# A change to a kernel

A Trainium2 kernel in Tile for eight cores. Each change is traced through the code before it is run; then its result is given, and at the end why.

## The inputs

From the reference program:

~~~python
D_MODEL = 1024
BATCH = 1
SEQ = 512
DEPTH = 1
D_MIX = D_MODEL
D_NSA = D_MIX // 2
D_CONV = D_MIX - D_NSA
HEAD_DIM = 64
N_HEADS = D_NSA // HEAD_DIM
N_KV = 2
REP = N_HEADS // N_KV
KV_W = N_KV * HEAD_DIM
N_GATES = 3 * N_HEADS
D_IN = D_NSA + 6 * KV_W + N_GATES + 3 * D_CONV
L_CMP = 32
S_CMP = 16
L_SLC = 64
N_SEL = 16
WINDOW = 512
Q_BLOCK = 128
CMP_HIDDEN = 256
CONV_W = 3
D_FF = 2816
N_BUCKETS = 32
MAX_DIST = 128
RMS_EPS = 1e-6
NEG = -1e30
FORCE_BONUS = 1e4
kernel_name = "hybrid_nsa_shortconv_convffn_block"
_drawn_inputs = setup_float32
def setup_float32(seed: int = 0) -> dict:
    key = jax.random.key(0)
    ks = jax.random.split(key, 20)
    def nrm(k, shape, scale):
        return jax.random.normal(k, shape, jnp.float32) * scale
    return {
        'x': nrm(ks[0], (BATCH, SEQ, D_MODEL), 1.0),
        'norm_mix_pre': 1.0 + nrm(ks[1], (DEPTH, D_MODEL), 0.05),
        'norm_mix_post': 1.0 + nrm(ks[2], (DEPTH, D_MODEL), 0.05),
        'norm_ffn_pre': 1.0 + nrm(ks[3], (DEPTH, D_MODEL), 0.05),
        'norm_ffn_post': 1.0 + nrm(ks[4], (DEPTH, D_MODEL), 0.05),
        'w_in': nrm(ks[5], (DEPTH, D_MODEL, D_IN), D_MODEL ** -0.5),
        'pe_cmp_k': nrm(ks[6], (DEPTH, L_CMP, HEAD_DIM), 0.5),
        'pe_cmp_v': nrm(ks[7], (DEPTH, L_CMP, HEAD_DIM), 0.5),
        'w_cmp_k1': nrm(ks[8], (DEPTH, L_CMP * HEAD_DIM, CMP_HIDDEN), (L_CMP * HEAD_DIM) ** -0.5),
        'w_cmp_k2': nrm(ks[9], (DEPTH, CMP_HIDDEN, HEAD_DIM), CMP_HIDDEN ** -0.5),
        'w_cmp_v1': nrm(ks[10], (DEPTH, L_CMP * HEAD_DIM, CMP_HIDDEN), (L_CMP * HEAD_DIM) ** -0.5),
        'w_cmp_v2': nrm(ks[11], (DEPTH, CMP_HIDDEN, HEAD_DIM), CMP_HIDDEN ** -0.5),
        'rel_bias': nrm(ks[12], (N_HEADS, N_BUCKETS), 0.5),
        'conv_mix_w': nrm(ks[13], (DEPTH, CONV_W, D_CONV), CONV_W ** -0.5),
        'w_out': nrm(ks[14], (DEPTH, D_MIX, D_MODEL), D_MIX ** -0.5),
        'w_ffn_up': nrm(ks[15], (DEPTH, D_MODEL, 2 * D_FF), D_MODEL ** -0.5),
        'ffn_conv_w': nrm(ks[16], (DEPTH, CONV_W, 2 * D_FF), CONV_W ** -0.5),
        'w_ffn_down': nrm(ks[17], (DEPTH, D_FF, D_MODEL), D_FF ** -0.5),
    }
def setup_float32(seed=0):
    import zlib
    import numpy as np
    out = dict(_drawn_inputs(seed))
    spreads = {}
    factors = {'pe_cmp_k': 3.597}
    for name, (base, spread) in spreads.items():
        noise = np.random.default_rng([zlib.crc32(name.encode()), seed]).standard_normal(out[name].shape)
        drawn = base * np.exp(spread * noise) if base else spread * noise
        out[name] = jnp.asarray(drawn.astype(out[name].dtype))
    for name, factor in factors.items():
        out[name] = (out[name] * factor).astype(out[name].dtype)
    return out
def setup_inputs():
    return {k: jnp.asarray(v).astype(jnp.bfloat16) for k, v in setup_float32(0).items()}
~~~

## The kernel

This version passes the check below. Parts that the changes do not touch are left out, as marked.

~~~python
import math
import ml_dtypes
import numpy as np
from concourse import bass, mybir
from concourse.libnrt import PhysicalAddress
from concourse.replica_groups import logical_to_physical_core_id
BF = mybir.dt.bfloat16
F32 = mybir.dt.float32
ACT = mybir.ActivationFunctionType
ALU = mybir.AluOpType
AX = mybir.AxisListType.X
GROUPS = [list(range(8))]
NEG = -1e30
EPS = 1e-6
NE = 992
NL = 383
D_FF = 2816
QUART = D_FF // 4
NT = 6
def input_shard_spec():
    every = ("core_a", "core_b", "hbm")
    return {
        "rel_bias": (every, None),
        "w_cmp_k1": (None, ("core_b", "hbm"), None),
        "w_cmp_v1": (None, ("core_b", "hbm"), None),
        "pe_cmp_k": (None, ("core_b", "hbm"), None),
        "pe_cmp_v": (None, ("core_b", "hbm"), None),
        "w_ffn_down": (None, ("core_b", "hbm"), None),
        "conv_mix_w": (None, None, every),
    }
def bucket(dist):
    d = np.maximum(dist, 0)
    df = np.maximum(d, 1).astype(np.float64)
    large = 16 + (np.log(df / 16) / math.log(128 / 16) * 16 + 1e-9).astype(np.int64)
    return np.where(d < 16, d, np.minimum(large, 31))
def one_hot_rows():
    dist = np.concatenate([np.arange(NE) - 511, 255 - np.arange(NL)])
    rows = np.zeros((33, NE + NL), np.float32)
    ok = dist >= 0
    rows[bucket(dist), np.arange(dist.size)] = 1.0
    rows[31, :] -= 1.0
    rows[:, ~ok] = 0.0
    rows[32, ~ok] = 1.0
    return rows
def bc(ap, dim, n):
    ap = ap.unsqueeze(dim)
    shape = list(ap.shape)
    shape[dim] = n
    return ap.broadcast_to(shape)
def kernel(tc, ins, outs):
    nc = tc.nc
    V, A, G, T, SP = nc.vector, nc.scalar, nc.gpsimd, nc.tensor, nc.sync
# ... lines 53 to 70 left out
    ):
        def bank(dtype=F32, cols=512, name="bk"):
            return ps.tile([128, cols], dtype, name=name, tag="b", bufs=4)
        def bank_e(dtype=F32, cols=512, name="be"):
            return ps.tile([128, cols], dtype, name=name, tag="e", bufs=4)
        def bank_d(dtype=F32, cols=512, name="bd"):
            return ps.tile([128, cols], dtype, name=name, tag="e", bufs=4)
        x_in = ins["x"]
        xt = [sb.tile([128, 1024], BF, name=f"xt{i}") for i in range(4)]
        cst = sb.tile([128, 385], BF, name="cst")
# ... lines 81 to 83 left out
        oh = sb.tile([33, NE + NL], BF, name="oh")
        gv = sb.tile([35, 128], BF, name="gv")
        tabc = sb.tile([33, 1], BF, name="tabc")
        pe_sb = sb.tile([8, 128], BF, name="pe_sb")
        mk = sb.tile([128, 16], BF, name="mk")
# ... lines 89 to 98 left out
        q4 = pid % 4
        w_in = ins["w_in"]
        wf = sb.tile([128, 8, 4, 128], BF, name="wf")
        wt = sb.tile([128, 8, 141], BF, name="wt")
        V.memset(wt[:, :, 64:65], 0.0)
        w1 = sb.tile([128, 8, 256], BF, name="w1")
        w2 = sb.tile([128, 2, 2, 64], BF, name="w2")
        def cols(c0, n):
            return w_in[0, :, bass.ds(c0, n)].rearrange("(k p) c -> p k c", p=128)
        kvo = grp * 64
        for gi, c0 in ((1, 768), (0, 512)):
# ... lines 110 to 113 left out
        for h, c0 in ((0, 896), (1, 1152)):
# ... lines 115 to 123 left out
        xo = sb.tile([68, 1024], BF, name="xo")
        gb = sb.tile([128, 256], BF, name="gb")
        wo = sb.tile([128, 8, 1024], BF, name="wo")
        wov = ins["w_out"][0].rearrange("(s r p) c -> s p r c", s=2, p=64)
        fcw = sb.tile([3, 2, QUART], BF, name="fcw")
        wup = sb.tile([128, 8, 2, QUART], BF, name="wup")
        wdn = sb.tile([128, NT, 1024], BF, name="wdn")
        wd = ins["w_ffn_down"][0]
        def behind(one, after):
            tc.add_manual_dep(
                one.ins,
                after.ins.name,
                mybir.DependencyInfo(mybir.DependencyClass.Sync, mybir.DependencyReason.DATA),
                reason="bulk loads give way to exchanges",
            )
        own = grp * 8 + q4
        def cmp_loads(after):
            first = SP.dma_start(w1[0:64], ins["w_cmp_k1"][0].rearrange("(l d) h -> d l h", d=64))
            behind(first, after)
            SP.dma_start(w1[64:128], ins["w_cmp_v1"][0].rearrange("(l d) h -> d l h", d=64))
        def more_loads(after):
            first = SP.dma_start(wf[:, :, 3, 0:64], cols(pid * 64 + 2328, 64))
            behind(first, after)
            SP.dma_start(wf[:, :, 3, 64:128], cols(pid * 64 + 1816, 64))
            SP.dma_start(w2[:, 0], ins["w_cmp_k2"][0].rearrange("(r p) d -> p r d", p=128))
            SP.dma_start(w2[:, 1], ins["w_cmp_v2"][0].rearrange("(r p) d -> p r d", p=128))
            SP.dma_start(xo[2:34, :], x_in[0, bass.ds(own * 32, 32), :])
            SP.dma_start(xo[0:2, :], x_in[0, bass.ds(((own + 15) % 16) * 32 + 30, 2), :])
            SP.dma_start(xo[34:68, :], x_in[0, bass.ds(own * 32 + 126, 34), :])
            for cq in range(4):
                SP.dma_start(gb[32 * cq : 32 * cq + 32, :], ins["norm_ffn_post"][0:1, 256 * cq : 256 * cq + 256].broadcast_to([32, 256]))
            bulk = []
            def bulk_dma(dst, src):
                one = SP.dma_start(dst, src)
                if len(bulk) >= 3:
                    behind(one, bulk[-3])
                    bulk.append(one)
            for r in range(0, 8, 2):
                for h in range(2):
                    bulk_dma(wo[64 * h : 64 * h + 64, r : r + 2], wov[h][:, r : r + 2])
            for s in range(2):
                SP.dma_start(fcw[:, s], ins["ffn_conv_w"][0, :, bass.ds(q4 * QUART + s * D_FF, QUART)])
            for a, b in ((0, 352), (352, 704)):
                for s in range(2):
                    for k in (0, 4):
                        bulk_dma(
                            wup[:, k : k + 4, s, a:b],
                            ins["w_ffn_up"][0, k * 128 : k * 128 + 512, bass.ds(q4 * QUART + (s * D_FF + a), b - a)].rearrange(
                                "(k p) c -> p k c", p=128
                            ),
                        )
        gT = sb.tile([128, 28], F32, name="gT")
        onesd = sb.tile([128, 128], BF, name="onesd")
        V.memset(onesd[:], 1.0 / 1024.0)
        wrm = sb.tile([128, 512], BF, name="wrm")
        V.memset(wrm[:], 0.0)
        def warm(n):
            p_w = bank_d(name="p_w")
            for _ in range(n):
                T.matmul(p_w[:], onesd[:], wrm[:], start=True, stop=True)
        epst = sb.tile([128, 1], F32, name="epst")
        V.memset(epst[:], EPS)
        epst8 = sb.tile([1, 8], F32, name="epst8")
        V.memset(epst8[:], EPS)
        tiny = sb.tile([1, 8], F32, name="tiny")
        def rsqrt(dst, ms, scale=1.0):
            A.activation(dst, ms, ACT.Ln, bias=epst[:], scale=scale)
            A.activation(dst, dst, ACT.Exp, scale=-0.5)
        QA = sb.tile([128, 3, 512], BF, name="QA")
        KA = sb.tile([128, 2, 512], BF, name="KA")
        KC = sb.tile([128, 31], BF, name="KC")
        VA = sb.tile([128, 4, 129], BF, name="VA")
        VC = sb.tile([31, 65], BF, name="VC")
        z = sb.tile([128, 516], BF, name="z")
        b_g = sb.tile([128, 514], BF, name="b_g")
# ... lines 199 to 208 left out
        xg = sb.tile([128, 8, 512], BF, name="xg")
        ss = sb.tile([128, 4], F32, name="ss")
        rs = sb.tile([128, 4], F32, name="rs")
        p_xs = {}
        def x_turn(i):
            for hf in range(2):
                p_x = (bank_e if hf else bank)(BF, 1024, "p_x")
                for k in range(4):
                    T.transpose(p_x[:, k * 128 : k * 128 + 128], xt[i][:, (hf * 4 + k) * 128 : (hf * 4 + k) * 128 + 128], ident)
                p_xs[i, hf] = p_x
        def x_square(i):
            junk = wk.tile([128, 1024], BF, name="junk")
            A.activation(junk[:], xt[i][:], ACT.Square, accum_out=ss[:, i : i + 1])
# ... lines 222 to 234 left out
        junk = wk.tile([128, 1024], BF, name="junk")
# ... lines 236 to 239 left out
        for i in range(4):
            x_turn(i)
            x_evac(i, 0)
            x_evac(i, 1)
        def to_quad(cc, pieces):
            for arm in tc.SwitchCoreId([mybir.EngineType.Pool], n=128):
                me = arm.logical % 8
                base = arm.logical - me % 4
                for moves, sem in pieces:
                    sends = []
                    w = 4 // len(moves)
                    for m in range(4):
                        pa = PhysicalAddress.from_phys(logical_to_physical_core_id(base + m), node_id=arm.node_id_4)
                        for j, (src, dst) in enumerate(moves):
                            sends.append(
                                bass.RemoteDMATransfer(
                                    dma_engine_mask=((1 << w) - 1) << (4 * m + w * j),
                                    srcs=[src],
                                    dsts=[bass.Dst(dst(me % 4), rid=pa.rid, pnc=pa.pnc, write_sem=sem.sem)],
                                )
                            )
                    cc.remote_dma_fused(sends)
        mine = bass.ds(q4 * 128, 128)
        ownA = sb.tile([128, 128], BF, name="ownA")
        ownK = sb.tile([128, 128], BF, name="ownK")
        ownV = sb.tile([128, 141], BF, name="ownV")
        allA = sb.tile([128, 4, 128], BF, name="allA")
        allK = sb.tile([128, 4, 128], BF, name="allK")
        allV = sb.tile([128, 4, 141], BF, name="allV")
        lr_sb = sb.tile([1, NE + NL], BF, name="lr_sb")
        for c0 in range(0, NE + NL, 512):
            n = min(512, NE + NL - c0)
            p_l = bank_d(name="p_l")
            T.matmul(p_l[0:1, 0:n], tabc[:], oh[:, c0 : c0 + n], start=True, stop=True)
            A.copy(lr_sb[:, c0 : c0 + n], p_l[0:1, 0:n])
        rsqrt(rs[:], ss[:], 1.0 / 1024.0)
        dg = sb.tile([128, 4, 128], BF, name="dg")
        V.tensor_tensor(dg[:], bc(ident, 1, 4), bc(rs[:], 2, 128), ALU.mult)
        G.memset(QA[64:128], 0.0)
        R = sb.tile([128, 512], BF, name="R")
        def project(gi):
            p = bank(name="p_g")
            for k in range(8):
                T.matmul(p[:], wf[:, k, gi, :], xg[:, k, :], start=(k == 0), stop=(k == 7))
            return p
        W = sb.tile([128, 256], BF, name="W")
        WcT = sb.tile([31, 512], BF, name="WcT")
        lap = lr_sb[:]
        pst = lap.ap[0][0]
        A.dma_start(W[:], bass.AP(lap.tensor, lap.offset + NE, [[pst, 1], [1, 128], [1, 256]]))
        A.dma_start(WcT[:], bass.AP(lap.tensor, lap.offset, [[pst, 1], [16, 31], [1, 512]]))
        for gi, kv in ((1, ownK), (0, ownA)):
            p = bank_e(name="p_kv")
            for k in range(8):
                T.matmul(p[:, 0:128], wf[:, k, gi, :], xg[:, k, mine], start=(k == 0), stop=(k == 7))
            one = V.tensor_copy(kv[:], p[:, 0:128])
        cmp_loads(one)
        p_R = bank_d(name="p_R")
        T.matmul(p_R[:], onesd[:], dg[:].rearrange("p i t -> p (i t)"), start=True, stop=True)
        A.activation(R[:], p_R[:], ACT.Copy, scale=1024.0)
        pq = project(2)
        p = bank_e(name="p_kv")
        for k in range(8):
            T.matmul(p[:, 0:141], xg[:, k, mine], wt[:, k, :], start=(k == 0), stop=(k == 7))
        more_loads(A.copy(ownV[:], p[:, 0:141]))
        V.scalar_tensor_tensor(QA[0:64, 0, :], pq[0:64, :], 0.125, R[0:64, :], ALU.mult, ALU.mult)
        with tc.collective(replica_groups=GROUPS, shared_outs=[allA[:], allK[:], allV[:]], sems=2, stream="kv") as cc:
            to_quad(
                cc,
                [
                    ([(ownK[:], lambda m: allK[:, m]), (ownA[:], lambda m: allA[:, m])], cc.sems[0]),
                    ([(ownV[:], lambda m: allV[:, m])], cc.sems[1]),
                ],
            )
            cc.wait_inc(cc.sems[0], 16, acquire=[allA[:], allK[:]])
            cc.wait_inc(cc.sems[1], 16, acquire=[allV[:]])
        p_pe = bank_d(BF, 1024, "p_pe")
        T.transpose(p_pe[:, 0:8], pe_sb[:], cst[0:8, 0:8])
        peT = sb.tile([128, 8], BF, name="peT")
        A.copy(peT[:], p_pe[:, 0:8])
        p_g2 = bank_d(BF, 1024, "p_g2")
        T.transpose(p_g2[:, 0:27], gv[0:27, :], cst[0:27, 0:27])
        A.copy(gT[:, 8:27], p_g2[:, 8:27])
        gTb = sb.tile([128, 8], BF, name="gTb")
        A.copy(gTb[:], p_g2[:, 16:24])
        g12 = sb.tile([128, 8], F32, name="g12")
        G.tensor_tensor(g12[:], gT[:, 8:16], gT[:, 16:24], ALU.mult)
        cwd = sb.tile([128, 3, 64], BF, name="cwd")
        for j in range(3):
            G.tensor_scalar(cwd[64:128, j, :], cst[64:128, 64:128], gT[64:128, 24 + j : 25 + j], None, ALU.mult)
        mx = sb.tile([128, 4, 3], BF, name="mx")
        def scores(a):
            p_a = {}
            for i in range(4):
                n = 128 * (i + 1)
                if i != 1:
                    p_s = bank(name="p_s")
                o_ap = p_s[:, 128 : 128 + n] if i == 1 else p_s[:, 0:n]
                p_a[i] = o_ap
                T.matmul(o_ap, QA[:, a, i * 128 : i * 128 + 128], KA[:, a, 0:n], start=True, stop=False)
                w0 = 0 if i else 128
                T.matmul(o_ap[:, n - 256 + w0 : n], flip, W[:, w0:256], start=False, stop=True)
            for i in range(4):
                V.reduce_max(mx[:, i, a : a + 1], p_a[i], AX)
        def keys(a):
            lo = slice(64 * a, 64 * a + 64)
            V.tensor_tensor(KA[0:64, a, :], allK[lo].rearrange("p m t -> p (m t)"), R[lo, :], ALU.mult)
        keys(0)
        scores(0)
        kvc = sb.tile([128, 520], BF, name="kvc")
        V.tensor_tensor(kvc[:, 0:512], allA[:].rearrange("p m t -> p (m t)"), R[:], ALU.mult)
        kvp = sb.tile([128, 8, 31], BF, name="kvp")
        V.tensor_tensor(
            kvp[:],
            kvc[:, bass.ds(q4 * 8, 496)].rearrange("p (n l) -> p l n", l=16)[:, 0:8, :],
            bc(peT[:], 2, 31),
            ALU.add,
        )
        keys(1)
        V.tensor_copy(QA[0:64, 1, :], QA[0:64, 0, :])
        G.tensor_copy(QA[0:64, 2, :], QA[0:64, 0, :])
        hq = sb.tile([128, 4, 4, 31], BF, name="hq")
        hs = sb.tile([128, 4, 31], BF, name="hs")
        for s in range(2):
            for hc in range(2):
                p_h = bank_d(name="p_h")
                for l in range(8):
                    T.matmul(
                        p_h[:, 0:31],
                        w1[64 * s : 64 * s + 64, l, hc * 128 : hc * 128 + 128],
                        kvp[64 * s : 64 * s + 64, l, :],
                        start=(l == 0),
                        stop=(l == 7),
                    )
                A.copy(hs[:, 2 * s + hc, :], p_h[:, 0:31])
        with tc.collective(replica_groups=GROUPS, shared_outs=[hq[:]], sems=1, stream="cmp") as cc:
            to_quad(cc, [([(hs[:], lambda m: hq[:, m])], cc.sems[0])])
            cc.wait_inc(cc.sems[0], 16, acquire=[hq[:]])
        V.tensor_tensor(b_g[64:128, 2:514], pq[64:128, :], R[64:128, :], ALU.mult)
        px = project(3)
        x_t = sb.tile([128, 512], BF, name="x_t")
        A.copy(x_t[64:128, :], px[0:64, :])
        c_g = sb.tile([128, 512], BF, name="c_g")
        A.copy(c_g[64:128, :], px[64:128, :])
        R2 = sb.tile([128, 512], BF, name="R2")
        G.tensor_tensor(R2[64:128], R[64:128], R[64:128], ALU.mult)
        G.tensor_tensor(c_g[64:128, :], c_g[64:128, :], R2[64:128, :], ALU.mult)
        G.tensor_tensor(z[64:128, 4:516], c_g[64:128, :], x_t[64:128, :], ALU.mult)
        xTo = sb.tile([128, 8, 68], BF, name="xTo")
        xg2 = sb.tile([128, 8, 68], BF, name="xg2")
        sqx = sb.tile([128, 8, 68], BF, name="sqx")
        msx = sb.tile([128, 68], F32, name="msx")
        twod = sb.tile([128, 128], BF, name="twod")
        G.memset(twod[:], 2.0 / 1024.0)
        mkf = sb.tile([128, 1], F32, name="mkf")
        def own_rows():
            p_xo = bank_e(BF, 1024, "p_xo")
            for k in range(8):
                T.transpose(p_xo[:, k * 68 : k * 68 + 68], xo[:, k * 128 : k * 128 + 128], cst[0:68, 0:68])
            V.tensor_copy(mkf[:], mk[:, 8:9])
            A.copy(xTo[:], p_xo[:, 0:544].rearrange("p (k t) -> p k t", k=8))
            A.activation(xTo[:, :, 0:2], xTo[:, :, 0:2], ACT.Copy, scale=mkf[:])
            G.tensor_tensor(xg2[:], xTo[:], bc(gTb[:], 2, 68), ALU.mult)
            G.tensor_tensor(sqx[:], xTo[:], xTo[:], ALU.mult)
        stg = sb.tile([128, 8, 2, 34], BF, name="stg")
        gl = sb.tile([128, 4, 3], F32, name="gl")
        sg = sb.tile([128, 4, 3], F32, name="sg")
        o_sw = [None] * 4
        pts = {}
        def values_in():
            V.tensor_tensor(VA[:], allV[:, :, 0:129], bc(rs[:], 2, 129), ALU.mult)
            V.memset(VA[:, :, 64:65], 1.0)
            V.tensor_tensor(gl[:], allV[:, :, bass.ds(q4 * 3 + 129, 3)], bc(rs[:], 2, 3), ALU.mult)
        def gates():
            V.tensor_scalar(gl[:], gl[:], -80.0, None, ALU.max)
            A.activation(sg[:], gl[:], ACT.Exp, scale=-1.0)
            V.tensor_scalar(sg[:], sg[:], 1.0, None, ALU.add)
            V.reciprocal(sg[:], sg[:])
            V.tensor_scalar(sg[:, 0, 0:1], sg[:, 0, 0:1], cst[:, 256:257], None, ALU.mult)
        def maxes(a):
            p_m = bank_e(BF, 1024, name="p_m")
            for i in range(4):
                T.transpose(p_m[64:65, i * 128 : i * 128 + 128], mx[:, i, a : a + 1], ident)
            A.mul(QA[64:65, a, :], p_m[64:65, 0:512], -1.0)
        def probs(a, *tiles):
            p_t = bank_e(name="p_t")
            pt = wk.tile([128, 512], BF, name="pt", bufs=4)
            c0 = 0
            for i in tiles:
                for jj in range(i + 1):
                    o_ap = p_t[:, c0 : c0 + 128]
                    near = jj >= i - 1
                    T.matmul(o_ap, KA[:, a, jj * 128 : jj * 128 + 128], QA[:, a, i * 128 : i * 128 + 128], start=True, stop=not near)
                    if near:
                        w0 = (jj - i + 1) * 128
                        T.matmul(o_ap, W[:, w0 : w0 + 128], flip, start=False, stop=True)
                    pts[i, a, jj] = pt[:, c0 : c0 + 128]
                    c0 += 128
            A.activation(pt[:, 0:c0], p_t[:, 0:c0], ACT.Exp)
        p_os = {}
        def values(a, *tiles):
            if a not in p_os:
                p_os[a] = bank(name="p_o")
            for i in tiles:
                for jj in range(i + 1):
                    T.matmul(p_os[a][:, i * 65 : i * 65 + 65], pts[i, a, jj], VA[:, jj, 64 * a : 64 * a + 65], start=(jj == 0), stop=(jj == i))
        ofs = {}
        def gated(a, p_o):
            pv = p_o[:, 0:260].rearrange("p (i d) -> p i d", i=4)
            rc = sb.tile([128, 4], F32, name=f"rc{a}")
            one, v0 = (0, 1) if a == 1 else (64, 0)
            V.reciprocal(rc[:], pv[:, :, one])
            V.tensor_tensor(rc[:], rc[:], sg[:, :, (a + 1) % 3], ALU.mult)
            ofs[a] = sb.tile([128, 4, 64], BF, name=f"of{a}")
            V.tensor_tensor(ofs[a][:], pv[:, :, v0 : v0 + 64], bc(rc[:], 2, 64), ALU.mult)
        p_ot = {}
        def mix(a, start, stop):
            for tt in range(2):
                if start:
                    p_ot[tt] = bank_d(name=f"p_ot{tt}")
                for g in range(2):
                    i = 2 * g + tt
                    o = g * 130
                    if i == 0:
                        if start:
                            T.matmul(p_ot[tt][0:64, 0:2], ofs[a][:, 0, :], wrm[:, 0:2], start=True, stop=False)
                    else:
                        T.matmul(p_ot[tt][0:64, o : o + 2], ofs[a][:, i - 1, :], ident[:, 126:128], start=start and g == 0, stop=False)
                    T.matmul(p_ot[tt][0:64, o + 2 : o + 130], ofs[a][:, i, :], ident, start=False, stop=stop and g == 1)
        he = sb.tile([128, 4, 31], BF, name="he")
        def cmp_hidden():
            p_hq = bank_e(name="p_hq")
            for m in range(4):
                T.matmul(p_hq[:, 0:124], ident, hq[:, m].rearrange("p a n -> p (a n)"), start=(m == 0), stop=(m == 3))
            th = sb.tile([128, 124], F32, name="th")
            A.activation(th[:], p_hq[:, 0:124], ACT.Square)
            V.tensor_scalar(th[:], th[:], 0.044715, 1.0, ALU.mult, ALU.add)
            V.tensor_tensor(th[:], p_hq[:, 0:124], th[:], ALU.mult)
            V.tensor_scalar(th[:], th[:], -48.0, None, ALU.max)
            return p_hq, th
        def cmp_exp(hidden):
            A.activation(hidden[1][:], hidden[1][:], ACT.Exp, scale=-2.0 * math.sqrt(2.0 / math.pi))
        def cmp_gelu(hidden):
            p_hq, th = hidden
            hf = he[:].rearrange("p a n -> p (a n)")
            V.tensor_scalar(th[:], th[:], 1.0, None, ALU.add)
            V.reciprocal(th[:], th[:])
            V.tensor_tensor(hf, th[:], p_hq[:, 0:124], ALU.mult)
        def cmp_kv():
            p_kc = bank_e(name="p_kc")
            for hc in range(2):
                T.matmul(p_kc[0:64, 0:31], w2[:, 0, hc, :], he[:, hc, :], start=(hc == 0), stop=(hc == 1))
            V.tensor_copy(KC[0:64, :], p_kc[0:64, 0:31])
            p_vc = bank_e(name="p_vc")
            for hc in range(2):
                T.matmul(p_vc[0:31, 0:64], he[:, 2 + hc, :], w2[:, 1, hc, :], start=(hc == 0), stop=(hc == 1))
            V.tensor_copy(VC[:, 0:64], p_vc[0:31, 0:64])
        def cmp_scores():
            p_s = bank(name="p_sc")
            for i in range(4):
                o_ap = p_s[:, i * 31 : i * 31 + 31]
                T.matmul(o_ap, QA[:, 2, i * 128 : i * 128 + 128], KC[:], start=True, stop=False)
                T.matmul(o_ap, WcT[:, i * 128 : i * 128 + 128], flip31, start=False, stop=True)
            V.reduce_max(mx[:, :, 2], p_s[:, 0:124].rearrange("p (i n) -> p i n", i=4), AX)
        pc = sb.tile([31, 512], BF, name="pc")
        def cmp_probs():
            p_t = bank_e(name="p_tc")
            T.matmul(p_t[0:31, :], KC[:], QA[:, 2, :], start=True, stop=False)
            T.matmul(p_t[0:31, :], flip31, WcT[:], start=False, stop=True)
            A.activation(pc[:], p_t[0:31, :], ACT.Exp)
        def cmp_values():
            p_oc = bank(name="p_oc")
            pv = p_oc[:, 0:260].rearrange("p (i d) -> p i d", i=4)
            for i in range(4):
                T.matmul(pv[:, i, :], pc[:, i * 128 : i * 128 + 128], VC[:], start=True, stop=True)
            return p_oc
        def windows(ap, g_step):
            st = ap.ap[-1][0]
            return bass.AP(ap.tensor, ap.offset, [list(ap.ap[0]), [g_step * st, 2], [32 * st, 4], [st, 34]])
        ev = sb.tile([128, 8, 68], BF, name="ev")
        def exchange(lo, stream):
            with tc.collective(replica_groups=GROUPS, shared_outs=[ev[lo : lo + 64]], sems=1, stream=stream) as cc:
                (recv,) = cc.sems
                inc = cc.remote_dma_broadcast_einops(
                    ev[lo : lo + 64], stg[lo : lo + 64].rearrange("p s t w -> p s (t w)"), remote_sem=recv, rearrange="R p S f -> S p R f"
                )
                cc.wait_inc(recv, inc, acquire=[ev[lo : lo + 64]])
        def conv():
            for tt in range(2):
                p_z = bank_e(name="p_z")
                for g in range(2):
                    t0 = 256 * g + 128 * tt
                    for j in range(3):
                        T.matmul(
                            p_z[64:128, g * 130 : g * 130 + 130],
                            cwd[64:128, j, :],
                            z[64:128, t0 + j : t0 + j + 130],
                            start=(j == 0),
                            stop=(j == 2),
                        )
                V.tensor_tensor(
                    stg[64:128, :, tt, :].rearrange("p (g m) w -> p g m w", g=2),
                    windows(p_z[64:128, :], 130),
                    windows(b_g[64:128, 128 * tt :], 256),
                    ALU.mult,
                )
            exchange(64, "cv")
        fw = sb.tile([128, 2, NT, 4], F32, name="fw")
        def conv_weights():
            p = bank(BF, 1024, "p_fw")
            for s in range(2):
                for c in range(5):
                    o = (s * NT + c) * 4
                    T.transpose(p[:, o : o + 3], fcw[:, s, c * 128 : c * 128 + 128], cst[0:3, 0:3])
                T.transpose(p[64 * s : 64 * s + 64, 20:23], fcw[:, s, 640:704], cst[0:3, 0:3])
            V.tensor_copy(fw[:, 0, 5, 0:3], p[:, 20:23])
            V.tensor_copy(fw[:, :, 0:5, 0:3], p[:, 0 : 8 * NT].rearrange("p (s c t) -> p s c t", s=2, t=4)[:, :, 0:5, 0:3])
        maxes(0)
        scores(1)
        values_in()
        gates()
        probs(0, 0, 1)
        probs(0, 2)
        hidden = cmp_hidden()
        cmp_exp(hidden)
        cmp_gelu(hidden)
        probs(0, 3)
        maxes(1)
        own_rows()
        cmp_kv()
        values(0, 0, 1)
        values(0, 2)
        probs(1, 0, 1)
        cmp_scores()
        probs(1, 2)
        values(0, 3)
        maxes(2)
        gated(0, p_os[0])
        probs(1, 3)
        conv()
        cmp_probs()
        values(1, 0, 1)
        values(1, 2)
        mix(0, True, False)
        values(1, 3)
        p_oc = cmp_values()
        gated(1, p_os[1])
        gated(2, p_oc)
        warm(1)
        mix(1, False, False)
        mix(2, False, True)
        V.tensor_copy(stg[0:64, :, 0, :].rearrange("p (g m) w -> p g m w", g=2), windows(p_ot[0][0:64, :], 130))
        A.copy(stg[0:64, :, 1, :].rearrange("p (g m) w -> p g m w", g=2), windows(p_ot[1][0:64, :], 130))
        exchange(0, "ao")
        p_c = bank_d(name="p_c")
        for f in range(8):
            T.matmul(p_c[:, 0:68], onesd[:], sqx[:, f, :], start=(f == 0), stop=(f == 7))
        A.copy(msx[:], p_c[:, 0:68])
        conv_weights()
        warm(4)
        def late_weights(after):
            for a in range(6):
                lo = 64 if a == 5 else 0
                one = SP.dma_start(wdn[lo:128, a], wd[a * 128 : a * 128 + 128 - lo, :])
                behind(one, after)
        yg = sb.tile([128, 8, 68], BF, name="yg")
        yg2 = sb.tile([128, 8, 68], BF, name="yg2")
        sq = sb.tile([128, 8, 68], BF, name="sq")
        sqg = sb.tile([128, 8, 68], BF, name="sqg")
        yx = sb.tile([128, 8, 68], BF, name="yx")
        for q in range(4):
            p = bank(name="p_y")
            pq = p[:, 0:136].rearrange("p (f t) -> p f t", f=2)
            fs2 = slice(2 * q, 2 * q + 2)
            for f in range(2):
                fo = (2 * q + f) * 128
                for r in range(8):
                    T.matmul(pq[:, f, :], wo[:, r, fo : fo + 128], ev[:, r, :], start=(r == 0), stop=(r == 7))
            one = A.activation(sq[:, fs2], pq, ACT.Square)
            if q == 0:
                late_weights(one)
            V.tensor_tensor(yg[:, fs2], pq, bc(gT[:, 8 + 2 * q : 10 + 2 * q], 2, 68), ALU.mult)
            V.tensor_tensor(yx[:, fs2], yg[:, fs2], xTo[:, fs2], ALU.mult)
            A.activation(sqg[:, fs2], yg[:, fs2], ACT.Square)
            V.tensor_tensor(yg2[:, fs2], pq, bc(g12[:, fs2], 2, 68), ALU.mult)
        p_ms = bank_d(name="p_ms")
        for f in range(8):
            T.matmul(p_ms[:, 0:68], onesd[:], sq[:, f, :], start=(f == 0), stop=(f == 7))
        p_ab = bank_d(name="p_ab")
        for f in range(8):
            T.matmul(p_ab[:, 0:68], onesd[:], sqg[:, f, :], start=(f == 0), stop=(f == 7))
        for f in range(8):
            T.matmul(p_ab[:, 68:136], twod[:], yx[:, f, :], start=(f == 0), stop=(f == 7))
        ry = sb.tile([128, 68], F32, name="ry")
        rsqrt(ry[:], p_ms[:, 0:68])
        warm(16)
        x2 = sb.tile([128, 8, 68], BF, name="x2")
        x2g = sb.tile([128, 8, 68], BF, name="x2g")
        xa = sb.tile([128, 2, 4, 4, 68], BF, name="xa")
        r2 = sb.tile([128, 68], F32, name="r2")
        V.tensor_tensor(r2[:], p_ab[:, 0:68], ry[:], ALU.mult)
        V.tensor_tensor(r2[:], r2[:], p_ab[:, 68:136], ALU.add)
        V.tensor_tensor(r2[:], r2[:], ry[:], ALU.mult)
        V.tensor_tensor(r2[:], r2[:], msx[:], ALU.add)
        V.tensor_scalar(r2[:], r2[:], 0.0, None, ALU.max)
        rsqrt(r2[:], r2[:])
        A.activation(tiny[:], r2[0:1, 0:8], ACT.Gelu_apprx_tanh)
        for h in range(2):
            hs_ = slice(4 * h, 4 * h + 4)
            V.tensor_tensor(x2g[:, hs_], yg2[:, hs_], bc(ry[:], 1, 4), ALU.mult)
            V.tensor_tensor(x2g[:, hs_], x2g[:, hs_], xg2[:, hs_], ALU.add)
            V.tensor_tensor(x2g[:, hs_], x2g[:, hs_], bc(r2[:], 1, 4), ALU.mult)
        with tc.collective(replica_groups=GROUPS, shared_outs=[xa[:]], sems=2, stream="quad") as cc:
            to_quad(cc, [([(x2g[:, 4 * h : 4 * h + 4], lambda m, h=h: xa[:, h, m])], cc.sems[h]) for h in range(2)])
            for h in range(2):
                cc.wait_inc(cc.sems[h], 16, acquire=[xa[:, h]])
        p_d = {}
        acts = []
        wmix = sb.tile([128, 8, 128], BF, name="wmix")
        G.tensor_copy(wmix[:].rearrange("p k (s c) -> p k s c", s=2), wup[:, :, :, 640:704])
        pairm = sb.tile([128, 128], F32, name="pairm")
        G.tensor_copy(pairm[:], cst[:, 128:256])
        def down(tt, c):
            lo = 64 if c == 5 else 0
            for h in range(2):
                if c == 0:
                    p_d[tt, h] = bank_e(name=f"p_d{tt}{h}")
                T.matmul(
                    p_d[tt, h][:],
                    acts[c][lo:128, tt * 128 : tt * 128 + 128],
                    wdn[lo:128, c, h * 512 : h * 512 + 512],
                    start=(c == 0),
                    stop=(c == NT - 1),
                )
        us, ts = {}, {}
        def up(c, s):
            p = bank(name="p_u")
            pu = p[:, 0:272].rearrange("p (m t) -> p m t", m=4)
            for k in range(8):
                lhs = wup[:, k, s, c * 128 : c * 128 + 128] if c < 5 else wmix[:, k, :]
                T.matmul(pu, lhs, xa[:, k // 4, :, k % 4, :], start=(k == 0), stop=(k == 7))
            u = p[:, 0:272].rearrange("p (m w) -> p m w", w=34)
            t = wk.tile([128, 8, 32], F32, name="t", bufs=4)
            A.activation(t[:], u[:, :, 2:34], ACT.Copy, scale=fw[:, s, c, 2:3])
            us[c, s], ts[c, s] = u, t
        def taps(c, s):
# ... lines 686 to 689 left out
            if s == 0 and c < 5:
                ge = wk.tile([128, 4, 2, 32], F32, name="ge", bufs=2)
# ... lines 692 to 694 left out
            ac = sb.tile([128, 256], BF, name=f"ac{c}")
# ... lines 696 to 698 left out
            else:
                ge = wk.tile([128, 4, 2, 32], F32, name="ge", bufs=2)
# ... lines 701 to 703 left out
        xw = sb.tile([128, 2, 256], BF, name="xw")
        def residual():
            p = bank_e(BF, 1024, "p_xr")
            for tt in range(2):
                for f in range(8):
                    lo = 32 * (f // 2)
                    o = tt * 256 + (f % 2) * 128
                    T.transpose(p[lo : lo + 32, o : o + 128], x2[:, f, tt * 34 + 2 : tt * 34 + 34], ident, tile_position=(0, lo))
            A.copy(xw[:], p[:, 0:512].rearrange("p (t c) -> p t c", t=2))
# ... lines 713 to 735 left out
        for tt in range(2):
            yd = sb.tile([128, 1024], BF, name=f"yd{tt}")
# ... lines 738 to 740 left out
            rcvs.append(sb.tile([128, 4, 256], BF, name=f"rcv{tt}"))
        A.preload_act_table_set("natural_log_exp_and_others")
        with tc.collective(replica_groups=GROUPS, shared_outs=[r[:] for r in rcvs], sems=2, stream="red") as cc:
# ... lines 744 to 766 left out
            for tt in range(2):
                cc.wait_inc(cc.sems[tt], 16, acquire=[rcvs[tt][:]])
        warm(4)
        for tt in range(2):
# ... lines 771 to 774 left out
            fs = sb.tile([128, 1], F32, name=f"fs{tt}")
            junk2 = wk.tile([128, 256], BF, name="junk2")
            A.activation(junk2[:], p_fs[0][:, 0:256], ACT.Square, accum_out=fs[:])
            yf = wk.tile([128, 256], F32, name="yf")
# ... lines 779 to 781 left out
            fr = sb.tile([128, 1], F32, name=f"fr{tt}")
            rsqrt(fr[:], p_q[:, 0:1])
            fin = sb.tile([128, 256], BF, name=f"fin{tt}")
            V.scalar_tensor_tensor(fin[:], yf[:], fr[:], xw[:, tt, :], ALU.mult, ALU.add)
            fins.append(fin)
        with tc.collective(replica_groups=GROUPS, shared_outs=[allf], sems=2, stream="out") as cc:
            for arm in tc.SwitchCoreId([mybir.EngineType.Pool, mybir.EngineType.SP, mybir.EngineType.Activation], n=128):
# ... lines 789 to 810 left out
                if me == 0:
                    for tt in range(2):
                        cc.wait_inc(cc.sems[tt], 96, acquire=[allf[:, tt]])
                        for h in range(2):
                            r0 = 256 * h + 128 * tt
                            (A if h else SP).dma_start(out[0, r0 : r0 + 128, :], allf[:, tt, h, :])
~~~

## The check

Each version is built for the chip and then run in the instruction-level simulator with its race detector on. The run must end, and the outputs must be finite and agree with the reference within bounds. A version can fail by a data race, a semaphore race, a deadlock, NaN or inf, wrong values, a read of memory that it has not written, or a refusal by the build. The simulator fills memory that was never written with NaN and refuses most reads of bytes that still belong to an earlier tile. Tile gives a tile its slot at its first write; tiles of one tag take their slots in the order in which the code first writes them, while other ready work may be reordered; a deadlock over slots is found when the kernel is built. The race detector takes semaphore waits and drains, with what follows from them, as order. Queue order serves between TensorE's matmuls and transposes, except in the row-tile case below; on another engine it does not order a compute instruction's write after an earlier compute instruction's read, whatever the distance. It also counts as data races, when nothing orders them, two engines on one PSUM bank and 32-partition quadrant, reads included; two matmuls from different row tiles of one tiling mode into one bank and quadrant; and two Pool instructions in which different Q7 cores both read or both write the same 16 partitions, the cores being counted from each operand's start partition. A wait on an engine's compute instruction covers its earlier compute instructions. Most reads of SBUF or PSUM bytes last written under another tensor's name are refused, padding included.

## Change 1, to the kernel above

~~~diff
--- before.py
+++ after.py
@@ -157,21 +157,22 @@
                 one = SP.dma_start(dst, src)
                 if len(bulk) >= 3:
                     behind(one, bulk[-3])
-                    bulk.append(one)
+                bulk.append(one)
             for r in range(0, 8, 2):
                 for h in range(2):
                     bulk_dma(wo[64 * h : 64 * h + 64, r : r + 2], wov[h][:, r : r + 2])
             for s in range(2):
                 SP.dma_start(fcw[:, s], ins["ffn_conv_w"][0, :, bass.ds(q4 * QUART + s * D_FF, QUART)])
-            for a, b in ((0, 352), (352, 704)):
-                for s in range(2):
-                    for k in (0, 4):
-                        bulk_dma(
-                            wup[:, k : k + 4, s, a:b],
-                            ins["w_ffn_up"][0, k * 128 : k * 128 + 512, bass.ds(q4 * QUART + (s * D_FF + a), b - a)].rearrange(
-                                "(k p) c -> p k c", p=128
-                            ),
-                        )
+            for n in range(3):
+                up_load(n, bulk_dma)
+        def up_load(n, issue):
+            c0, sd, k = 352 * (n // 4), n // 2 % 2, 4 * (n % 2)
+            return issue(
+                wup[:, k : k + 4, sd, c0 : c0 + 352],
+                ins["w_ffn_up"][0, k * 128 : k * 128 + 512, bass.ds(q4 * QUART + (sd * D_FF + c0), 352)].rearrange(
+                    "(k p) c -> p k c", p=128
+                ),
+            )
         gT = sb.tile([128, 28], F32, name="gT")
         onesd = sb.tile([128, 128], BF, name="onesd")
         V.memset(onesd[:], 1.0 / 1024.0)
@@ -183,8 +184,8 @@
                 T.matmul(p_w[:], onesd[:], wrm[:], start=True, stop=True)
         epst = sb.tile([128, 1], F32, name="epst")
         V.memset(epst[:], EPS)
-        epst8 = sb.tile([1, 8], F32, name="epst8")
-        V.memset(epst8[:], EPS)
+        one1 = sb.tile([128, 1], F32, name="one1")
+        V.memset(one1[:], 1.0)
         tiny = sb.tile([1, 8], F32, name="tiny")
         def rsqrt(dst, ms, scale=1.0):
             A.activation(dst, ms, ACT.Ln, bias=epst[:], scale=scale)
@@ -267,11 +268,12 @@
         allK = sb.tile([128, 4, 128], BF, name="allK")
         allV = sb.tile([128, 4, 141], BF, name="allV")
         lr_sb = sb.tile([1, NE + NL], BF, name="lr_sb")
+        p_ls = []
         for c0 in range(0, NE + NL, 512):
             n = min(512, NE + NL - c0)
             p_l = bank_d(name="p_l")
             T.matmul(p_l[0:1, 0:n], tabc[:], oh[:, c0 : c0 + n], start=True, stop=True)
-            A.copy(lr_sb[:, c0 : c0 + n], p_l[0:1, 0:n])
+            p_ls.append((c0, n, p_l))
         rsqrt(rs[:], ss[:], 1.0 / 1024.0)
         dg = sb.tile([128, 4, 128], BF, name="dg")
         V.tensor_tensor(dg[:], bc(ident, 1, 4), bc(rs[:], 2, 128), ALU.mult)
@@ -282,6 +284,8 @@
             for k in range(8):
                 T.matmul(p[:], wf[:, k, gi, :], xg[:, k, :], start=(k == 0), stop=(k == 7))
             return p
+        for c0, n, p_l in p_ls:
+            A.copy(lr_sb[:, c0 : c0 + n], p_l[0:1, 0:n])
         W = sb.tile([128, 256], BF, name="W")
         WcT = sb.tile([31, 512], BF, name="WcT")
         lap = lr_sb[:]
@@ -294,23 +298,21 @@
                 T.matmul(p[:, 0:128], wf[:, k, gi, :], xg[:, k, mine], start=(k == 0), stop=(k == 7))
             one = V.tensor_copy(kv[:], p[:, 0:128])
         cmp_loads(one)
-        p_R = bank_d(name="p_R")
-        T.matmul(p_R[:], onesd[:], dg[:].rearrange("p i t -> p (i t)"), start=True, stop=True)
-        A.activation(R[:], p_R[:], ACT.Copy, scale=1024.0)
-        pq = project(2)
+        pq = bank(name="p_g")
+        for k in range(8):
+            if k == 4:
+                p_R = bank_d(name="p_R")
+                T.matmul(p_R[:], onesd[:], dg[:].rearrange("p i t -> p (i t)"), start=True, stop=True)
+                A.activation(R[:], p_R[:], ACT.Copy, scale=1024.0)
+            T.matmul(pq[:], wf[:, k, 2, :], xg[:, k, :], start=(k == 0), stop=(k == 7))
         p = bank_e(name="p_kv")
         for k in range(8):
             T.matmul(p[:, 0:141], xg[:, k, mine], wt[:, k, :], start=(k == 0), stop=(k == 7))
         more_loads(A.copy(ownV[:], p[:, 0:141]))
         V.scalar_tensor_tensor(QA[0:64, 0, :], pq[0:64, :], 0.125, R[0:64, :], ALU.mult, ALU.mult)
         with tc.collective(replica_groups=GROUPS, shared_outs=[allA[:], allK[:], allV[:]], sems=2, stream="kv") as cc:
-            to_quad(
-                cc,
-                [
-                    ([(ownK[:], lambda m: allK[:, m]), (ownA[:], lambda m: allA[:, m])], cc.sems[0]),
-                    ([(ownV[:], lambda m: allV[:, m])], cc.sems[1]),
-                ],
-            )
+            to_quad(cc, [([(ownK[:], lambda m: allK[:, m]), (ownA[:], lambda m: allA[:, m])], cc.sems[0])])
+            to_quad(cc, [([(ownV[:], lambda m: allV[:, m])], cc.sems[1])])
             cc.wait_inc(cc.sems[0], 16, acquire=[allA[:], allK[:]])
             cc.wait_inc(cc.sems[1], 16, acquire=[allV[:]])
         p_pe = bank_d(BF, 1024, "p_pe")
@@ -328,6 +330,7 @@
         for j in range(3):
             G.tensor_scalar(cwd[64:128, j, :], cst[64:128, 64:128], gT[64:128, 24 + j : 25 + j], None, ALU.mult)
         mx = sb.tile([128, 4, 3], BF, name="mx")
+        p_ss = {}
         def scores(a):
             p_a = {}
             for i in range(4):
@@ -339,8 +342,10 @@
                 T.matmul(o_ap, QA[:, a, i * 128 : i * 128 + 128], KA[:, a, 0:n], start=True, stop=False)
                 w0 = 0 if i else 128
                 T.matmul(o_ap[:, n - 256 + w0 : n], flip, W[:, w0:256], start=False, stop=True)
+            p_ss[a] = p_a
+        def smax(a):
             for i in range(4):
-                V.reduce_max(mx[:, i, a : a + 1], p_a[i], AX)
+                V.reduce_max(mx[:, i, a : a + 1], p_ss[a][i], AX)
         def keys(a):
             lo = slice(64 * a, 64 * a + 64)
             V.tensor_tensor(KA[0:64, a, :], allK[lo].rearrange("p m t -> p (m t)"), R[lo, :], ALU.mult)
@@ -356,35 +361,26 @@
             ALU.add,
         )
         keys(1)
-        V.tensor_copy(QA[0:64, 1, :], QA[0:64, 0, :])
-        G.tensor_copy(QA[0:64, 2, :], QA[0:64, 0, :])
+        smax(0)
+        A.copy(QA[0:64, 1, :], QA[0:64, 0, :])
+        A.copy(b_g[64:128, 2:514], pq[64:128, :])
         hq = sb.tile([128, 4, 4, 31], BF, name="hq")
         hs = sb.tile([128, 4, 31], BF, name="hs")
         for s in range(2):
+            p_h = bank_d(name="p_h")
             for hc in range(2):
-                p_h = bank_d(name="p_h")
                 for l in range(8):
                     T.matmul(
-                        p_h[:, 0:31],
+                        p_h[:, 31 * hc : 31 * hc + 31],
                         w1[64 * s : 64 * s + 64, l, hc * 128 : hc * 128 + 128],
                         kvp[64 * s : 64 * s + 64, l, :],
                         start=(l == 0),
                         stop=(l == 7),
                     )
-                A.copy(hs[:, 2 * s + hc, :], p_h[:, 0:31])
+            A.copy(hs[:, 2 * s : 2 * s + 2].rearrange("p a n -> p (a n)"), p_h[:, 0:62])
         with tc.collective(replica_groups=GROUPS, shared_outs=[hq[:]], sems=1, stream="cmp") as cc:
             to_quad(cc, [([(hs[:], lambda m: hq[:, m])], cc.sems[0])])
             cc.wait_inc(cc.sems[0], 16, acquire=[hq[:]])
-        V.tensor_tensor(b_g[64:128, 2:514], pq[64:128, :], R[64:128, :], ALU.mult)
-        px = project(3)
-        x_t = sb.tile([128, 512], BF, name="x_t")
-        A.copy(x_t[64:128, :], px[0:64, :])
-        c_g = sb.tile([128, 512], BF, name="c_g")
-        A.copy(c_g[64:128, :], px[64:128, :])
-        R2 = sb.tile([128, 512], BF, name="R2")
-        G.tensor_tensor(R2[64:128], R[64:128], R[64:128], ALU.mult)
-        G.tensor_tensor(c_g[64:128, :], c_g[64:128, :], R2[64:128, :], ALU.mult)
-        G.tensor_tensor(z[64:128, 4:516], c_g[64:128, :], x_t[64:128, :], ALU.mult)
         xTo = sb.tile([128, 8, 68], BF, name="xTo")
         xg2 = sb.tile([128, 8, 68], BF, name="xg2")
         sqx = sb.tile([128, 8, 68], BF, name="sqx")
@@ -407,8 +403,8 @@
         o_sw = [None] * 4
         pts = {}
         def values_in():
-            V.tensor_tensor(VA[:], allV[:, :, 0:129], bc(rs[:], 2, 129), ALU.mult)
-            V.memset(VA[:, :, 64:65], 1.0)
+            G.tensor_tensor(VA[:], allV[:, :, 0:129], bc(rs[:], 2, 129), ALU.mult)
+            G.memset(VA[:, :, 64:65], 1.0)
             V.tensor_tensor(gl[:], allV[:, :, bass.ds(q4 * 3 + 129, 3)], bc(rs[:], 2, 3), ALU.mult)
         def gates():
             V.tensor_scalar(gl[:], gl[:], -80.0, None, ALU.max)
@@ -472,9 +468,8 @@
             for m in range(4):
                 T.matmul(p_hq[:, 0:124], ident, hq[:, m].rearrange("p a n -> p (a n)"), start=(m == 0), stop=(m == 3))
             th = sb.tile([128, 124], F32, name="th")
-            A.activation(th[:], p_hq[:, 0:124], ACT.Square)
-            V.tensor_scalar(th[:], th[:], 0.044715, 1.0, ALU.mult, ALU.add)
-            V.tensor_tensor(th[:], p_hq[:, 0:124], th[:], ALU.mult)
+            A.activation(th[:], p_hq[:, 0:124], ACT.Square, scale=math.sqrt(0.044715))
+            V.scalar_tensor_tensor(th[:], th[:], 1.0, p_hq[:, 0:124], ALU.add, ALU.mult)
             V.tensor_scalar(th[:], th[:], -48.0, None, ALU.max)
             return p_hq, th
         def cmp_exp(hidden):
@@ -482,8 +477,8 @@
         def cmp_gelu(hidden):
             p_hq, th = hidden
             hf = he[:].rearrange("p a n -> p (a n)")
-            V.tensor_scalar(th[:], th[:], 1.0, None, ALU.add)
-            V.reciprocal(th[:], th[:])
+            A.activation(th[:], th[:], ACT.Ln, bias=one1[:])
+            A.activation(th[:], th[:], ACT.Exp, scale=-1.0)
             V.tensor_tensor(hf, th[:], p_hq[:, 0:124], ALU.mult)
         def cmp_kv():
             p_kc = bank_e(name="p_kc")
@@ -554,54 +549,66 @@
                 T.transpose(p[64 * s : 64 * s + 64, 20:23], fcw[:, s, 640:704], cst[0:3, 0:3])
             V.tensor_copy(fw[:, 0, 5, 0:3], p[:, 20:23])
             V.tensor_copy(fw[:, :, 0:5, 0:3], p[:, 0 : 8 * NT].rearrange("p (s c t) -> p s c t", s=2, t=4)[:, :, 0:5, 0:3])
+        x_t = sb.tile([128, 512], BF, name="x_t")
+        c_g = sb.tile([128, 512], BF, name="c_g")
+        G.tensor_tensor(b_g[64:128, 2:514], b_g[64:128, 2:514], R[64:128, :], ALU.mult)
+        G.tensor_copy(QA[0:64, 2, :], QA[0:64, 0, :])
+        def project3(k0):
+            for k in range(k0, k0 + 4):
+                T.matmul(px[:], wf[:, k, 3, :], xg[:, k, :], start=(k == 0), stop=(k == 7))
+        values_in()
+        scores(1)
         maxes(0)
-        scores(1)
-        values_in()
-        gates()
+        smax(1)
         probs(0, 0, 1)
         probs(0, 2)
+        probs(0, 3)
+        px = bank_e(name="p_g")
+        project3(0)
+        maxes(1)
         hidden = cmp_hidden()
+        project3(4)
         cmp_exp(hidden)
+        V.tensor_tensor(c_g[64:128, :], px[64:128, :], R[64:128, :], ALU.mult)
+        probs(1, 0, 1)
         cmp_gelu(hidden)
-        probs(0, 3)
-        maxes(1)
-        own_rows()
+        V.tensor_tensor(x_t[64:128, :], px[0:64, :], R[0:64, :], ALU.mult)
+        G.tensor_tensor(z[64:128, 4:516], c_g[64:128, :], x_t[64:128, :], ALU.mult)
+        probs(1, 2)
+        gates()
         cmp_kv()
+        cmp_scores()
+        probs(1, 3)
         values(0, 0, 1)
         values(0, 2)
-        probs(1, 0, 1)
-        cmp_scores()
-        probs(1, 2)
+        maxes(2)
         values(0, 3)
-        maxes(2)
+        cmp_probs()
         gated(0, p_os[0])
-        probs(1, 3)
+        values(1, 0, 1)
         conv()
-        cmp_probs()
-        values(1, 0, 1)
         values(1, 2)
+        values(1, 3)
+        own_rows()
         mix(0, True, False)
-        values(1, 3)
+        gated(1, p_os[1])
         p_oc = cmp_values()
-        gated(1, p_os[1])
+        mix(1, False, False)
         gated(2, p_oc)
-        warm(1)
-        mix(1, False, False)
         mix(2, False, True)
         V.tensor_copy(stg[0:64, :, 0, :].rearrange("p (g m) w -> p g m w", g=2), windows(p_ot[0][0:64, :], 130))
-        A.copy(stg[0:64, :, 1, :].rearrange("p (g m) w -> p g m w", g=2), windows(p_ot[1][0:64, :], 130))
+        sent = A.copy(stg[0:64, :, 1, :].rearrange("p (g m) w -> p g m w", g=2), windows(p_ot[1][0:64, :], 130))
         exchange(0, "ao")
+        for n in range(3, 8):
+            one = up_load(n, SP.dma_start)
+            if n == 3:
+                behind(one, sent)
         p_c = bank_d(name="p_c")
         for f in range(8):
             T.matmul(p_c[:, 0:68], onesd[:], sqx[:, f, :], start=(f == 0), stop=(f == 7))
         A.copy(msx[:], p_c[:, 0:68])
         conv_weights()
         warm(4)
-        def late_weights(after):
-            for a in range(6):
-                lo = 64 if a == 5 else 0
-                one = SP.dma_start(wdn[lo:128, a], wd[a * 128 : a * 128 + 128 - lo, :])
-                behind(one, after)
         yg = sb.tile([128, 8, 68], BF, name="yg")
         yg2 = sb.tile([128, 8, 68], BF, name="yg2")
         sq = sb.tile([128, 8, 68], BF, name="sq")
@@ -615,9 +622,7 @@
                 fo = (2 * q + f) * 128
                 for r in range(8):
                     T.matmul(pq[:, f, :], wo[:, r, fo : fo + 128], ev[:, r, :], start=(r == 0), stop=(r == 7))
-            one = A.activation(sq[:, fs2], pq, ACT.Square)
-            if q == 0:
-                late_weights(one)
+            A.activation(sq[:, fs2], pq, ACT.Square)
             V.tensor_tensor(yg[:, fs2], pq, bc(gT[:, 8 + 2 * q : 10 + 2 * q], 2, 68), ALU.mult)
             V.tensor_tensor(yx[:, fs2], yg[:, fs2], xTo[:, fs2], ALU.mult)
             A.activation(sqg[:, fs2], yg[:, fs2], ACT.Square)
@@ -648,7 +653,12 @@
             hs_ = slice(4 * h, 4 * h + 4)
             V.tensor_tensor(x2g[:, hs_], yg2[:, hs_], bc(ry[:], 1, 4), ALU.mult)
             V.tensor_tensor(x2g[:, hs_], x2g[:, hs_], xg2[:, hs_], ALU.add)
-            V.tensor_tensor(x2g[:, hs_], x2g[:, hs_], bc(r2[:], 1, 4), ALU.mult)
+            sent = V.tensor_tensor(x2g[:, hs_], x2g[:, hs_], bc(r2[:], 1, 4), ALU.mult)
+        for a in range(6):
+            lo = 64 if a == 5 else 0
+            one = SP.dma_start(wdn[lo:128, a], wd[a * 128 : a * 128 + 128 - lo, :])
+            if a == 0:
+                behind(one, sent)
         with tc.collective(replica_groups=GROUPS, shared_outs=[xa[:]], sems=2, stream="quad") as cc:
             to_quad(cc, [([(x2g[:, 4 * h : 4 * h + 4], lambda m, h=h: xa[:, h, m])], cc.sems[h]) for h in range(2)])
             for h in range(2):
~~~

### Trace

1. The hunks, in order.
- `bulk.append(one)` leaves the `if`; three `wup` pieces stay in `more_loads`, and `up_load(n, issue)` serves all eight.
- `epst8` goes; `one1` [128,1] F32 comes.
- Three `p_l` banks (tag "e") are kept in `p_ls` and copied later.
- `p_R` is written inside the `pq` loop; `to_quad` for "kv" becomes two calls.
- `scores` is split from `smax`; QA plane 1 and raw `b_g` are copied by ACT.
- `p_h` holds two groups per bank; the old `px` block goes.
- VA moves to Pool; the GELU pieces are rewritten.
- Phase order changes: `px` in tag "e", six `pt` tiles in four slots, `own_rows` later.
- `wup` 3..7 are written after `sent`, and `wdn` after the last `x2g` write.

2. Bulk loads. Formerly `bulk` stayed empty, so `len(bulk) >= 3` was never true. Now load 3 waits on load 0, load 4 on load 1, and load 10 on load 7; there are 8 `wo` loads and 3 `wup` loads. Each edge points backwards, so none makes a cycle. `up_load` is defined before `more_loads` is first called.

3. Is all of `wup` written? With `c0, sd, k = 352 * (n // 4), n // 2 % 2, 4 * (n % 2)`: n=0 gives (0,0,0), n=3 gives (0,1,4), n=4 gives (352,0,0), n=7 gives (352,1,4). All eight blocks appear once. `wmix` reads columns 640:704 from n=4..7, which are issued before it in the code. n=3 waits on the ACT copy `sent`, which needs no later SP load: `wo` was issued earlier and `wup` is first used after "quad". The first `wdn` load waits on a VectorE instruction that needs neither `wdn` nor late `wup`. No cycle appears.

4. `p_ls`. 1375 columns give n = 512, 512, 351: three "e" tiles. The first `p_kv` can take the fourth slot; the second can take one that a `p_l` gives up through an ACT copy written before it. By data those copies wait on their matmuls only. They also precede the `W` and `WcT` DMAs that read `lr_sb`. `epst8` has no reader in the printed lines; a reader in omitted lines cannot be judged.

5. `p_R` in mid-group. Does its `start=True` break `pq`? The Trainium skill's PSUM page limits the clear to the output's own bank and quadrants. `pq` is tag "b" and `p_R` tag "e", hence different banks; k=4..7 still accumulate.

6. The "kv" sends. First call: w=2, four senders × two moves × two engines = 16 on `sems[0]`. Second: w=4, four × four = 16 on `sems[1]`. Both waits are still 16 and the semaphores are distinct; each core sends before needing its peers' data. The two switches add no third increment.

7. `p_h`. hc=0 writes columns 0:31 and finishes; hc=1 writes 31:62. The second start clears bits, not data, and the first group adds nothing afterwards, so 62 columns are sound. s=0 uses rows 0:64 and s=1 rows 64:128, but each s has its own tile, so two row tiles do not share a live bank. `hs[:, 2*s : 2*s+2]` flattened is 62 wide; s=0,1 fill all four planes.

8. Tag "b". `pq` plus `scores(0)` is 1+3 = 4 banks. `scores(1)` needs three: `smax(0)` frees three, and `A.copy(b_g...)` with the QA write frees `pq`. QA plane 1 is written by ACT before `scores(1)`, and row 64 is zero from the QA memset until `maxes(1)`. `maxes(1)` follows `smax(1)`, so the score pass sees zero and `probs` sees minus the maximum.

9. `px`. `project3(0)` issues k=0..3 and `project3(4)` k=4..7; between them `p_m` and `p_hq` use other banks, so accumulation holds. `c_g` takes PSUM 64:128 and R 64:128; `x_t` takes PSUM 0:64 and R 0:64, output at 64. Each has one PSUM input and one SBUF input. R holds the same value on every partition, so z = c·x·R², as before. `b_g` is written by ACT and then scaled by R on Pool before `conv` reads it; Tile orders this chain.

10. Pool operands. `b_g`, R, VA, `allV`, `rs`, QA, `c_g`, `x_t` are SBUF, so the ban on Pool in PSUM is met. VA and its column-64 memset both start at partition 0 and span 128, so each Q7 core meets its own partitions. The `b_g` and `z` operations start all operands at 64. `QA[0:64, 2]` is copied before `cmp_scores`. No changed core mapping between dependent Pool instructions appears.

11. GELU. `scale=math.sqrt(0.044715)` inside Square gives 0.044715h²; `(th + 1) * h` matches the old product. Only `p_hq` is a PSUM input. The clamp −48 bounds the exponent at about 76.6, so Exp is near 1.8e33 and finite; Ln(1+t) then Exp(−·) is the reciprocal. `one1` is filled on 128 partitions first. The Trainium skill's ScalarE page puts exp and ln together in one set.

12. Slots for `pt`: can #5 deadlock? Order: #1 `probs(0,0,1)`, #2 `probs(0,2)`, #3 `probs(0,3)`, #4 `probs(1,0,1)`, #5 `probs(1,2)`, #6 `probs(1,3)`, with `bufs=4`. #5 needs #1 free, yet `values(0, 0, 1)`, its reader, is written after #6. Likewise #6 needs #2, read by `values(0, 2)`. So the build must place later ready work ahead of the blocked Exp.

13. What do those readers need? VA, #1, #2 and `p_o` in tag "b", preceded by `p_sc`. `p_sc` needs KC, hence `p_kc`. In "e" the old `px`, `p_hq` and `p_t` of #4 drain without #5; blocked `p_t` of #5 and #6 hold at most two slots, leaving two for `p_kc` and `p_vc`. `p_sc` needs no `pt`. Thus `values(0, 0, 1)` becomes ready, frees #1, then `values(0, 2)` frees #2. Slot allocation occurs at the Exp, not at the `pt` call, and other ready work may move ahead: no cycle.

14. Remaining order. `gates` precedes `gated(0)`; `own_rows` precedes `p_c`. `p_ot0` and `p_ot1` hold two "e" banks through three mixes, and no other "e" tile is first written between. `project` and `warm(1)` leave no waits behind. SBUF use falls with R2 gone.

15. Weighing. No fault is certain. The riskiest new access is the first write of `pt` #5, closed by `values(0, 0, 1)` depending on nothing behind #5; if the build could not hoist it, the failure would be a slot deadlock. The lesser risk is an unseen use of `epst8`. The forecast is a pass.

Verdict before the run: it passes the check (chance of passing: 75 in 100).

### Result

The version deadlocked.

~~~text
concourse.bass_interp.DeadlockException: Deadlock detected!
Tile pt_933 (needed by I-939, InstActivation from kernel.py::434) is waiting for a slot of tag 'pt' (without tag= or offset=, a tile's tag is its name) of pool 'wk' (bufs=4); all of that tag's slots are held by pt_867, pt_876, pt_884, pt_919.
If the tiles on a line above must be live at the same time, raise bufs= for their tag or give some of them another tag.
Core 0, ins I-941, InstActivation from kernel.py::411 deadlocked waiting for instruction I-939, InstActivation from kernel.py::434 to start in instruction I-941
Core 0, ins I-942, InstTensorScalarPtr from kernel.py::412 deadlocked waiting for instruction I-941, InstActivation from kernel.py::411 to complete in instruction I-942
Core 0, ins I-943, InstReciprocal from kernel.py::413 deadlocked waiting for instruction I-942, InstTensorScalarPtr from kernel.py::412 to complete in instruction I-943
Core 0, ins I-944, InstTensorScalarPtr from kernel.py::414 deadlocked waiting for instruction I-943, InstReciprocal from kernel.py::413 to complete in instruction I-944
Core 0, ins I-948, InstTensorCopy from kernel.py::487 deadlocked waiting for instruction I-944, InstTensorScalarPtr from kernel.py::414 to start in instruction I-948
Core 0, ins I-952, InstTensorCopy from kernel.py::491 deadlocked waiting for instruction I-948, InstTensorCopy from kernel.py::487 to start in instruction I-952
Core 0, ins I-954, InstMatmult from kernel.py::496 deadlocked waiting for instruction I-948, InstTensorCopy from kernel.py::487 to complete in instruction I-954
Core 0, ins I-955, InstMatmult from kernel.py::497 deadlocked waiting for instruction I-954, InstMatmult from kernel.py::496 to start in instruction I-955
Core 0, ins I-956, InstMatmult from kernel.py::496 deadlocked waiting for instruction I-948, InstTensorCopy from kernel.py::487 to complete in instruction I-956
Core 0, ins I-956, InstMatmult from kernel.py::496 deadlocked waiting for inst
~~~

## Trying a fix

The Exp I-939 (line 434) needs `pt_933`, the fifth `pt`, while `pt_867`, `pt_876`, `pt_884` and `pt_919` hold all four slots. The change moved `values(0, 0, 1)`, the first slot's reader, behind `probs(1, 3)`. The message closes the loop that step 13 missed. The Exp of `gates`, I-941 (411), queues behind I-939 on ScalarE; I-942 to I-944 (412 to 414) follow on VectorE; the `KC` and `VC` copies I-948 and I-952 (487, 491) queue behind them; `cmp_scores` (496, 497) waits for `KC`. The message is cut there, but `values(0, 0, 1)` is written later on TensorE, and its `p_o` is first written after `p_sc` in tag "b". The three `probs` calls of each of two branches make six tiles. Six slots supply them and keep the new phase order, which moving `values` would alter.

~~~diff
--- before.py
+++ after.py
@@ -420,5 +420,5 @@
         def probs(a, *tiles):
             p_t = bank_e(name="p_t")
-            pt = wk.tile([128, 512], BF, name="pt", bufs=4)
+            pt = wk.tile([128, 512], BF, name="pt", bufs=6)
             c0 = 0
             for i in tiles:
~~~

Six `pt` tiles in six slots leave no Exp waiting for `values`, so `gates`, `cmp_kv` and `cmp_scores` can proceed. Two slots add 2 KiB per partition; dropping `R2` returned 1 KiB. The PSUM tags still turn over: `px`, `p_hq` and the score banks have readers that need no later bank. The main risk is a race or a wrong value that the deadlock hid, perhaps in the new Pool accesses or the Ln form of the reciprocal. Chance of passing: 77 in 100.

The patched version passed the check.

The run confirms that six slots remove the deadlock and that no race or wrong value lay behind it; the patched version was not run on a chip. The patch cures the fault, keeps the change's phase order and gives up 2 KiB per partition. The forecast's "need no later bank" holds by data only: `project3(4)`, which completes `px`, is issued after `p_m` and `p_hq`, and the `Ln` and `Exp` before the last read of `p_hq` queue behind the Exp of `probs(1, 0, 1)`, whose `p_t` is a later bank. No printed line shows another place to mend.

## Why change 1 failed

The rule is that a slot is free only after its tile's last use, for these `pt` tiles a read, and the check's statement that other ready work may be reordered does not guarantee that a reader moves ahead where the engines' order is fixed, as `tc.manual_schedule` fixes it here. The waits on a start of I-941, I-948 and I-952 are places behind earlier work of the same engine, not data dependencies. Before the change three `pt` tiles were written before `values(0, 0, 1)` and `values(0, 2)` freed two, so `bufs=4` sufficed.

On a chip. The build stops while the instructions are being ordered, so no program exists and nothing reaches a chip.

The trace in hindsight. Step 12 found the place and the count. Step 13 closed it wrongly with "`p_sc` needs no `pt`" and "other ready work may move ahead". It followed data and bank needs only, took permission to reorder as a guarantee, and left out the call of `gates` between `probs(1, 2)` and `cmp_kv`.

Step 13 also counts the `p_t` of #6 against `p_kc` and `p_vc`, although #6 is written after both.

Step 15 named the slot deadlock as its riskiest case but ranked it below a pass. Its ground, that `values(0, 0, 1)` depends on nothing behind #5, is false and repeats the error of step 13. Its other worry, `epst8`, is no fault: the patched version lacks it too and passes.

To carry over. When calls are reordered, count the tiles of a tag written before the last reader of the earliest of them. If that exceeds `bufs` and the engines' order is fixed, as under `tc.manual_schedule`, follow the blocked write through later work on its own engine, what other engines need from that work, and the other tags up to that reader, and do not rely on the build moving the reader ahead.
